# A change to a kernel

A Trainium2 kernel in raw Bass. Each change is traced through the code before it is run; then its result is given, and at the end why.

## The inputs

From the reference program:

~~~python
D_MODEL = 1024
BATCH = 1
SEQ = 512
DEPTH = 2
N_BRANCH = 4
MIX_W = D_MODEL // N_BRANCH
HEAD_DIM = 64
BLOCK = 128
A_HEADS = MIX_W // HEAD_DIM
A_KV = A_HEADS // 2
WINDOW = 128
B_HEADS = MIX_W // HEAD_DIM
B_KV = B_HEADS // 2
ROPE_THETA = 10000.0
GRID_W = 64
C_VDIM = HEAD_DIM
C_DIM = C_VDIM // 2
C_HEADS = MIX_W // C_VDIM
C_KV = C_HEADS // 2
D_HEADS = 4
D_KDIM = MIX_W // D_HEADS
D_VDIM = MIX_W // D_HEADS
CHUNK = 64
N_META = 16
FRONT = (-N_META) % BLOCK
META_END = FRONT + N_META
N_BUCKETS = 32
MAX_DIST = 128
D_FF = -(-(8 * D_MODEL) // (3 * 256)) * 256
RMS_EPS = 1e-6
MASK_VALUE = -1e30
F_FLOOR = 1e-30
IN_TOTAL = sum(IN_WIDTHS)
DEPTH_2 = 1
D_MIX = D_MODEL
D_ATTN = D_MIX // 2
N_Q_HEADS = D_ATTN // HEAD_DIM
N_KV_HEADS = 2
Q_PER_KV = N_Q_HEADS // N_KV_HEADS
BLOCK_2 = WINDOW
D_SSM = D_MIX - D_ATTN
SSM_GROUP = 16
N_SSM_GROUPS = D_SSM // SSM_GROUP
STATE = 64
D_KV = N_KV_HEADS * HEAD_DIM
D_IN = D_ATTN + 2 * D_KV + D_SSM
N_MOD = 9
EPS = 1e-6
def setup_inputs(seed=0):
    out = dict(first_inputs(seed))
    for name, value in second_inputs(seed + 1).items():
        if name != "x":
            out[name + "_2"] = value
    return out
def setup_inputs(seed=0):
    import zlib
    import numpy as np
    out = dict(_drawn_inputs(seed))
    spreads = {}
    factors = {'attn_sink': 8.0,
     'qk_norm_q': 8.0,
     'qk_norm_k': 8.0,
     'g_pre_ff1_2': 5.242,
     'g_post_ff1_2': 7.494,
     'g_pre_mix_2': 3.354,
     'g_post_mix_2': 4.084,
     'attn_sinks_2': 16.856,
     'ssm_a_re_2': 64.0,
     'ssm_a_im_2': 30.728,
     'ssm_log_step_2': 38.936,
     'ssm_b_re_2': 41.84,
     'ssm_b_im_2': 46.504,
     'ssm_c_re_2': 45.928,
     'ssm_c_im_2': 42.96,
     'ssm_b_glu_2': 22.33,
     'g_attn_out_2': 5.579,
     'g_ssm_out_2': 6.019,
     'g_pre_ff2_2': 5.651,
     'g_post_ff2_2': 8.0}
    for name, (base, spread) in spreads.items():
        noise = np.random.default_rng([zlib.crc32(name.encode()), seed]).standard_normal(out[name].shape)
        drawn = base * np.exp(spread * noise) if base else spread * noise
        out[name] = __import__('jax').numpy.asarray(drawn.astype(out[name].dtype))
    for name, factor in factors.items():
        out[name] = (out[name] * factor).astype(out[name].dtype)
    return out
~~~

## The kernel

This version passes the check below. Parts that the changes do not touch are left out, as marked.

~~~python
from contextlib import ExitStack
import numpy as np
import concourse.bass as bass
from concourse import mybir
F32 = mybir.dt.float32
F32R = mybir.dt.float32r
ALU = mybir.AluOpType
ACT = mybir.ActivationFunctionType
AX = mybir.AxisListType.X
P = 128
D = 1024
KT = D // P
META, SEQ = 16, 512
L = META + SEQ
# ... lines 15 to 17 left out
FT = DFF // P
EPS = 1e-6
# ... lines 20 to 22 left out
TILES = [(a, a + P) for a in range(META, L, P)] + [(0, META)]
NT = len(TILES)
CG = 256
FH = FT // 2
# ... lines 27 to 37 left out
ROWW = BIASW + P - 1
# ... lines 39 to 45 left out
def pack(parts):
    at, off = {}, 0
    for name, n in parts:
        at[name] = (off, off + n)
        off += n
    return at, off
PARAMS, NPAR = pack([("ln_mix", 16), ("ln_ffn", 16), ("ln_final", 8), ("sink", 8), ("bias_tab", 8),
# ... lines 53 to 59 left out
CONSTS, NCON = pack([("ident", P), ("mean1024", P), ("mean512", P),
# ... lines 61 to 63 left out
def constants():
# ... lines 65 to 80 left out
    for lev in range(NLEV):
        H, B = 1 << lev, 2 << lev
# ... lines 83 to 124 left out
    cut = np.cumsum([256, 128, 128, 256, 128, 128, 256, 128, 128, 256, 256, 256, 256, 256])
# ... lines 126 to 186 left out
    def __init__(self, n, terms, pieces, rows=P, loads=(), split=False):
        self.n, self.terms, self.pieces, self.rows, self.loads, self.split = n, terms, pieces, rows, loads, split
        self.buf, self.turn = n % NB, n // NB
class Load:
    def __init__(self, n, src, kts, cols=CG, s=None):
        self.n, self.src, self.kts, self.slot, self.turn, self.done = n, src, kts, n % NS, n // NS, None
        self.cols, self.s = cols, s
FULL = [(0, L // 2), (L // 2, L)]
TOKENS = [(META, L)]
def build(nc, ins, out_dram):
    with ExitStack() as ctx:
# ... lines 198 to 200 left out
        def rounded(name, place=None):
            at, cols = places[place or name]
# ... lines 203 to 207 left out
        H, U, Y = (t[:, :].rearrange("p (k c) -> p k c", k=KT) for t in (Ht, Ut, Yt))
# ... lines 209 to 213 left out
        cross = sb("cross", 256)
        X = sb("work", 14784)
        toep = sb("toep", 4 * BIASW + 4 * 384 + 4 * NT * META)
        T = sb("temps", KT * L)
        E = sb("extra", NT * 512)
# ... lines 219 to 221 left out
        PS = ctx.enter_context(nc.psum_tensor("acc", [P, 8, 512], F32))
# ... lines 223 to 230 left out
        mean = {D: part(con, CONSTS, "mean1024"), 512: part(con, CONSTS, "mean512")}
# ... lines 232 to 237 left out
        gain = lambda name, l=0: par[:, PARAMS[name][0] + 8 * l:PARAMS[name][0] + 8 * l + 8]
        at_small = [0]
        def cell(n):
            at_small[0] += n
            return small[:, at_small[0] - n:at_small[0]]
        negm, sums, rcp = (cell(16) for _ in range(3))
        cfac, esink = cell(8), cell(8)
        metamin, nsink, subg, halfg = cell(4), cell(8), cell(2), cell(2)
        stat6, zerocol = cell(6), cell(1)
        lamc, lamt = cell(2), cell(8)
        cact = cell(8)
        mod = cell(MODS)
        fold = cell(56)
# ... lines 251 to 256 stand in the diff
        LZ = X[:, z0:z0 + NT * 512].rearrange("p (t c) -> p t c", t=NT)
        VD = X[:, z0 + NT * 512:z0 + NT * 768].rearrange("p (t c) -> p t c", t=NT)
        base = z0 + NT * 768
        fm_tile = lambda i: X[:, base + i * L:base + (i + 1) * L]
# ... lines 261 to 267 left out
        MERGED, MERGEDR = (t[:, :].rearrange("p (k c) -> p k c", k=KT) for t in (T, TR))
        T8 = TR[:, 0:KT * L].rearrange("p (k c) -> p k c", k=KT)
        HIDH, HIDL = (XR[:, a * L:(a + FH) * L].rearrange("p (k c) -> p k c", k=FH) for a in (0, FH))
        xa = FT * L
        G = [X[:, xa + i * L:xa + (i + 1) * L] for i in range(2)]
        TMP = X[:, xa + 2 * L:xa + 3 * L]
        SQ = [X[:, xa + (3 + i) * L:xa + (4 + i) * L] for i in range(2)]
        RINV = X[:, xa + 5 * L:xa + 6 * L]
        CB = toep[:, 0:4 * BIASW].rearrange("p (h c) -> p h c", h=4)
# ... lines 277 to 280 left out
        PTM = cross[0:META, :].rearrange("p (i c) -> p i c", i=2)
# ... lines 282 to 299 left out
        GP = [toep[:, y0 + 2 * L + 264 * i:y0 + 2 * L + 264 * (i + 1)] for i in range(2)]
        GT = toep[:, y0 + 2 * L + 528:y0 + 2 * L + 792]
        AT = [toep[:, y0 + 2 * L + 792 + P * i:y0 + 2 * L + 792 + P * (i + 1)].rearrange("p (i t) -> p i t", i=2)
              for i in range(2)]
        AC = [cross[:, P * i:P * (i + 1)].rearrange("p (i t) -> p i t", i=2) for i in range(2)]
# ... lines 305 to 315 left out
        ADA = [E[:, 0:2048].rearrange("p (k c) -> p k c", k=KT), toep[:, y0:y0 + 2048].rearrange("p (k c) -> p k c", k=KT)]
        ADACC = [E[:, 2048 + 256 * i:2304 + 256 * i] for i in range(2)]
# ... lines 318 to 325 left out
        s0 = 9 * L + 512
        span = lambda t, a, n: t[:, a:a + n]
        pair_of = lambda t, a: [span(t, a + 512 * c, 512) for c in range(2)]
        pairs3 = lambda x: x.rearrange("p (i c) -> p i c", i=NPAIR)
# ... lines 330 to 335 stand in the diff
        STAGE = [span(toep, y0 + 1024 * i, 1024) for i in range(2)]
        SIDE = pair_of(toep, y0 + 2048)
        ssm_store = nc.dram_tensor("ssm_store", (3 * STEP, P, 1024), F32)
        BT = lambda j, c, q: span(T, 1024 * (STEP - 1 - j) + 512 * c + P * q, P)
        CA = lambda j, c: span(toep, 1024 * (j - 1) + 512 * c, 512)
        WAVE = lambda q, c: span(X, s0 + 1024 * q + 512 * c, 512)
        KD0 = s0 + 4096
        KD = lambda q, lag: span(X, KD0 + 512 * q + P * lag, P)
        MP = [span(X, xa + 512 * k, 512) for k in range(4)]
        WS, ZS = pair_of(toep, 4096), pair_of(X, xa + 2048)
        ZO = [pair_of(E, 1536), pair_of(Yt, 4 * L)]
        def level_product(eng, e, src, rows, lev, upper):
# ... lines 348 to 352 left out
            else:
                return None
            return eng.tensor_tensor(view(e[:, lev, :]), view(e[:, lev, :]), view(src), ALU.mult)
        names = []
# ... lines 357 to 363 stand in the diff
        names += """ada_summed mod_ready""".split()
        names += """rope_stats rope_ready rope_turned b_heads_ready marks_cleared""".split()
        names += """att_scores att_meta att_min att_es att_exp att_esink
            att_r att_mix att_turned att_pt att_ptm att_pv att_spread att_out y_ready
            c_squared c_stat c_stat_ready c_rooted c_spread c_ready""".split()
        names += """sums_rounded log_high log_low gate_floored dz_gate dz_log state_cleared g_sums g_exp g_kf g_query_x g_key_x g_z g_ez
            g_kz g_pairs g_masked g_at g_half g_o g_state g_unit state_ready o_squared o_stat o_stat_ready o_rooted
            o_spread o_scaled dmix_ready""".split()
        names += """u_shifted proj_full proj_read dt_ready ssm_args ssm_tanh ssm_sin ang_ready fc_ready ba_ready b_turned bt_staged ssm_made
            bt_loaded waves_loaded ca_loaded kd_cleared k_made kd_ready bu_ready bu_read scanned z_ready
            ssm_out ssm_y gelu_ready ssm_ready""".split()
        names += """vector_chain scalar_chain pool_chain out_stored""".split()
        S = {n: sem(n) for n in names}
# ... lines 377 to 386 left out
        def load(src, kts, split=False, cols=CG, at=None):
            loads.append(Load(len(loads), src, kts, cols, len(splits) if split else None))
            loads[-1].at = at
            if split:
                splits.append(loads[-1])
            return loads[-1]
        def job(terms, pieces, rows=P, use=(), split=False):
            jobs.append(Job(len(jobs), terms, pieces, rows, use, split))
            for ld in use:
                ld.done = (lin_full[jobs[-1].buf], jobs[-1].turn + 1)
# ... lines 397 to 399 left out
        def high(ld):
            if ld.at is not None:
                return ld.at.rearrange("p (k c) -> p k c", k=ld.kts)
# ... lines 403 to 406 left out
        def split_job(ld, rows, col, xs, pieces):
            w = lambda part, k: part[:, k, col:col + P]
            return job([(w(high(ld), k), w(low(ld), k), h, l) for k, (h, l) in zip(rows, xs)], pieces, use=[ld], split=True)
        def early(src, kts, cols):
            a = 1024 * (len(loads) % NS)
            return load(src, kts, split=True, cols=cols, at=TR[:, a:a + 1024])
        def fm_jobs(lds, rhs, pieces, halves=(0, 1), kts=None):
            made = []
            for half in halves:
                terms, k = [], 0
                for ld in lds:
                    for i in range(ld.kts if kts is None else kts):
                        terms.append((slot(ld)[:, i, half * P:half * P + P], rhs[:, k, :]))
                        k += 1
# ... lines 421 to 430 stand in the diff
        def parts(whole, low_part, high_part, ready, pieces, scale=1.0, gain=None, bias=None):
            marks = [(mark("x_high"), mark("x_low")) for _ in whole]
            return dict(whole=whole, low=low_part, high=high_part, ready=ready, pieces=pieces, scale=scale, gain=gain, bias=bias,
# ... lines 434 to 439 left out
        def ffn(n, high_part, wp, wd, pieces, signal, ada=False, scaled=None, bias=None):
            x = (parts(each(H), each(UR), each(high_part), n["ready"], pieces, gain=scaled) if scaled is not None else
                 parts(each(U), each(UR), each(high_part), n["done"], pieces, bias=bias))
            f = dict(norm=n, x=x, pairs=[], down=[[], []], pieces=pieces, signal=signal, scaled=scaled is not None)
            for half in range(2):
                for i in range(FH * half, FH * half + FH):
                    pair = [split_job(load(wp[i, c], KT, split=True, cols=P), range(KT), 0, tiles_of(f["x"], range(KT)),
                                      pieces) for c in range(2)]
                    f["pairs"].append(pair)
                    if ada and 2 <= i < 20:
                        ada_jobs.append(job(None, [(0, 2)]))
                        ada_jobs[-1].freed = mark("mod_ready")
                    pair[0].freed = mark("act_ready") if scaled is None else mark("gate_scaled")
                    pair[1].freed = mark("hidden_ready")
                for i in range(KT):
                    ld = load(wd[half, i], FH, split=True, cols=P)
                    f["down"][half].append(split_job(ld, range(FH), 0, [(HIDH[:, k, :], HIDL[:, k, :]) for k in range(FH)],
                                                     pieces))
                    f["down"][half][-1].freed = mark(signal)
            f["ready"] = [j.freed for j in f["down"][1]]
            return f
        layers = []
        x_there = [(x_loaded[k // 2], 16) for k in range(KT)]
        h_there = x_there
        for l in range(DEPTH):
# ... lines 465 to 504 left out
            for i in (FDQ, FDQ + 1, FDG, FDG + 1):
                a = 1024 * (i - FDQ)
                ld = load(ins["w_fm"][l, i], KT, split=True, cols=P, at=toep_r[:, a:a + 1024])
# ... lines 508 to 512 left out
            ly["xy"][3]["ready"] = [(S["dmix_ready"], l + 1)] * 2
            a, z = pieces[0][0], pieces[-1][1]
            ly["cuts"] = [(a, (a + z) // 2), ((a + z) // 2, z)]
            ly["gw"] = [load(ins["w_gb"][l, n, k], KT + 2, split=True, cols=P) for n in range(4) for k in range(KT)]
            for i, ld in enumerate(ly["gw"]):
                ld.done = (S["piece_branch"], NPIECE * l + 2 * i + 2)
# ... lines 519 to 521 left out
            for i in range(KT):
                ld = load(ins["w_out"][l, i], KT, split=True, cols=P)
                ly["out"].append(split_job(ld, range(KT), 0, tiles_of(ly["xm"], range(KT)), pieces))
            for j in ly["out"]:
                j.freed = mark("h_done")
            ly["norm_ffn"] = norm(H, [j.freed for j in ly["out"]], range(KT), pieces, None, total=fm_tile(3))
            ly["ffn"] = ffn(ly["norm_ffn"], YR, ins["w_pair"][l], ins["w_down"][l], pieces, "h_done", ada=True,
# ... lines 529 to 537 stand in the diff
        b2["u"] = []
        for i in range(6, 10):
            b2["u"] += fm_jobs([load(ins["w_in2"][i], KT, cols=P)], U, TOKENS, (0,))
        for j in b2["u"]:
            j.freed = mark("fm_ready")
        b2["qkv"] = [load(ins["w_in2"][i], KT, cols=P) for i in range(6)]
        for i, ld in enumerate(b2["qkv"]):
            ld.done = (S["proj_full"], i + 1)
        b2["glu"] = []
        for i in range(4):
            b2["glu"] += fm_jobs([load(ins["w_glu"][i], 4, cols=P)], UF3, TOKENS, (0,))
        for j in b2["glu"]:
            j.freed = mark("gate_ready")
        n_attn_ready, n_ssm_ready = [], [mark("ssm_ready") for _ in range(4)]
        b2["n_attn"] = norm(Y, n_attn_ready, range(4), TOKENS)
        b2["n_ssm"] = norm(Y, n_ssm_ready, range(4, 8), TOKENS)
        b2["x_out"] = parts(each(U), each(UR), each(T8), b2["n_attn"]["done"] + b2["n_ssm"]["done"], TOKENS)
        b2["out"] = []
        for i in range(KT):
            ld = load(ins["w_out2"][i], KT, split=True, cols=P)
            b2["out"].append(split_job(ld, range(KT), 0, tiles_of(b2["x_out"], range(KT)), TOKENS))
        for j in b2["out"]:
            j.freed = mark("f_done")
        b2["postmix"] = norm(Y, [j.freed for j in b2["out"]], range(KT), TOKENS, "h_done", total=TMP)
        b2["pre2"] = norm(H, b2["postmix"]["done"], range(KT), TOKENS)
        b2["ffn2"] = ffn(b2["pre2"], T8, ins["w2_pair"], ins["w2_down"], TOKENS, "f_done", bias=mod[:, 48:56])
        b2["post2"] = norm(Y, b2["ffn2"]["ready"], range(KT), TOKENS, "h_done", total=TMP)
# ... lines 565 to 579 left out
        def layer_attention(l, kind):
            q, k, v = {"A": (AQ, AK, TAV), "B": (BQ, BK, TBV), "C": (CQ, CK, TCV)}[kind]
            for t, (a, z) in enumerate(TILES[:NT - l]):
                rows, tiles = z - a, range(4)
                if kind == "A":
                    tiles = [0] if t == NT - 1 else range(max(t - 1, 0), min(t + 2, 4))
# ... lines 586 to 612 left out
        for ly in layers:
# ... lines 614 to 639 left out
        for ly in layers:
# ... lines 641 to 664 left out
        def two(ap, pieces):
            a, z = pieces[0][0], pieces[-1][1]
            return ap[:, a:z].rearrange("p (s c) -> p s c", s=len(pieces))
        def acc(j, pieces=None):
# ... lines 669 to 672 left out
        def done(eng, ld):
            eng.wait_ge(*ld.done)
# ... lines 675 to 686 left out
        def _(pool):
            chain = [0]
            def link(ins_):
                chain[0] += 1
                ins_.then_inc(S["pool_chain"], 1)
                pool.wait_ge(S["pool_chain"], chain[0])
# ... lines 693 to 710 left out
            def load_biases():
                for h in range(4):
                    at = lambda row: row * P * (ROWW + 1)
# ... lines 714 to 777 left out
            def residual_out(ready):
                for i in range(4):
                    wait(pool, ready[2 * i + 1])
                    pool.dma_start(h_store[:, 2 * i:2 * i + 2, :], H[:, 2 * i:2 * i + 2, :]).then_inc(S["h_stored"], 16)
# ... lines 782 to 788 left out
            def second_block():
# ... lines 790 to 806 left out
                nc.gpsimd.memset(span(X, KD0, 2048), 0.0).then_inc(S["kd_cleared"], 1)
# ... lines 808 to 823 left out
        def _(pe):
            mm, turn = nc.tensor.matmul, nc.tensor.transpose
            def split_lin(j, tiles=()):
# ... lines 827 to 830 left out
                for s, (a, z) in enumerate(j.pieces):
                    for i, (wh, wl, xh, xl) in enumerate(j.terms):
                        if s == 0 and tiles:
                            wait(pe, tiles[i])
# ... lines 835 to 856 left out
            def lin(j, tiles=()):
# ... lines 858 to 861 left out
                for s, (a, z) in enumerate(j.pieces):
                    for i, (w, x) in enumerate(j.terms):
                        if s == 0 and tiles:
                            wait(pe, tiles[i])
                        last = mm(PB[j.buf][0:j.rows, s, 0:z - a], w, x[:, a:z], start=i == 0,
                                  stop=i == len(j.terms) - 1)
                last.then_inc(lin_full[j.buf], 1)
            def mean_tile(n, i):
                x = SQ[i % 2]
                if i == 0 and n["n"]:
                    pe.wait_ge(S["mean_read"], n["n"])
                if i == 0 and n["total"] is not None:
                    x = n["total"]
                    pe.wait_ge(S["sq_used"], n["sq0"] + KT - 2)
                else:
                    pe.wait_ge(S["sq_ready"], n["sq0"] + i + 1)
                for s, (a, z) in enumerate(n["pieces"]):
                    last = mm(n["acc"][:, s, :], mean[P * len(n["tiles"])], x[:, a:z],
                              start=i == 0, stop=i == len(n["tiles"]) - 1)
                last.then_inc(S["sq_used"], 1)
# ... lines 882 to 887 stand in the diff
                        g, u = f["pairs"][i]
                        if ssm and i in TURN_AT:
                            turn_inputs(TURN_AT.index(i))
                        split_lin(g, f["x"]["is_low"] if i == 0 else ())
                        if i == 0 and f["scaled"]:
                            mean_square(f["norm"])
                        split_lin(u)
                        if ada is not None and 2 <= i < 20:
                            modulation(ada + i - 2)
                    for i, j in enumerate(f["down"][half]):
                        split_lin(j, [u.freed for _, u in f["pairs"][FH * half:FH * half + FH]] if i == 0 else ())
# ... lines 899 to 907 left out
            def modulation(i):
# ... lines 909 to 911 left out
                for half in range(2):
                    last = mm(PB[j.buf][:, 0, half:half + 1], ADACC[i % 2][:, half * P:half * P + P], onecol,
# ... lines 914 to 961 left out
            def values(c):
# ... lines 963 to 965 left out
                if i:
                    pe.wait_ge(S["att_r"], n + 1)
                    for m in range(2):
                        for j in range(2):
                            at = 4 * ((n - 1 + m) % 4) + (2 * j if c["kind"] == "C" else j)
# ... lines 971 to 1082 left out
            def linear_attention(ly):
                l = ly["l"]
                tiles = list(enumerate(TILES))
# ... lines 1086 to 1212 left out
            def bias_rows():
                pe.wait_ge(S["start_loaded"], 48)
                pe.wait_ge(S["params_loaded"], 16)
                for j in bias_jobs:
                    if j.n >= NB:
                        wait(pe, jobs[j.n - NB].freed)
                    for w, x in j.terms:
                        mm(PS[0:8, 2 * j.buf, 0:389], w, x, start=True, stop=True).then_inc(lin_full[j.buf], 1)
            pe.wait_ge(S["means_loaded"], 16)
            def first_block():
                for ly in layers:
                    l = ly["l"]
                    mean_square(ly["norm"])
# ... lines 1226 to 1234 left out
                        pe.wait_ge(S["consts_loaded"], 16)
                    attention(ly["C"][0], ly["B"][1], turns=ly["B"][0], l=l)
                    linear_attention(ly)
                    staged_lin(ly["out"][0:2], ly["xm"])
# ... lines 1239 to 1248 stand in the diff
                mean_square(b2["premix"])
                for i, j in enumerate(b2["u"]):
                    lin(j, [(S["u_shifted"], k + 1) for k in range(KT)] if i == 0 else ())
                wait(pe, b2["u"][-1].freed)
# ... lines 1253 to 1259 left out
                mean_square(b2["n_attn"])
                mean_square(b2["n_ssm"])
                for i, j in enumerate(b2["out"]):
                    split_lin(j, b2["x_out"]["is_low"] if i == 0 else ())
                mean_square(b2["postmix"])
                mean_square(b2["pre2"])
                ffn(b2["ffn2"])
                mean_square(b2["post2"])
# ... lines 1268 to 1342 left out
        def _(act):
            A = nc.scalar.activation
            def square(n, i):
                a, z = n["pieces"][0][0], n["pieces"][-1][1]
                kept = n["total"] is not None
                used = n["sq0"] + (max(i - 2, 0) if kept else i - 1)
                if used > 0:
                    act.wait_ge(S["sq_used"], used)
                wait(act, n["ready"][i])
# ... lines 1352 to 1361 stand in the diff
                root(n, rinv_used)
            def empty(j, dst, name, func=ACT.Copy, **kw):
                full(act, j)
                return A(dst, acc(j), func, **kw).then_inc(S[name], 1)
            def high_weights(ld):
                act.wait_ge(w_ready[ld.slot], 16 * (ld.turn + 1))
                if ld.s >= NHIGH and ld.at is None:
                    done(act, splits[ld.s - NHIGH])
                A(high(ld), slot(ld), ACT.Copy).then_inc(S["w_high"], 1)
            def advance(ld):
                done(act, ld)
                if ld.n + 2 < len(loads) and loads[ld.n + 2].s is not None:
                    high_weights(loads[ld.n + 2])
            def high_tile(p, k):
                if p["ready"]:
                    wait(act, p["ready"][k])
                x, xh = (two(p[n][k], p["pieces"]) for n in ("whole", "high"))
                if p["bias"] is not None:
                    A(xh, x, ACT.Identity, bias=p["bias"][:, k:k + 1]).then_inc(S["x_high"], 1)
                else:
                    A(xh, x, ACT.Copy, scale=p["scale"] if p["gain"] is None else p["gain"][:, k:k + 1]
# ... lines 1383 to 1404 left out
            def ffn(f, then=None, ssm=False):
                if f["scaled"]:
                    root(f["norm"])
                else:
                    high_tiles(f["x"])
                for half in range(2):
                    for i in range(FH * half, FH * half + FH):
                        g, u = f["pairs"][i]
                        if f["scaled"]:
                            gate = two(G[i % 2], f["pieces"])
                            wait(act, g.freed)
                            A(gate, gate, ACT.Silu).then_inc(S["silu_ready"], 1)
                        else:
                            if i >= 2:
                                wait(act, f["pairs"][i - 2][1].freed)
                            empty(g, two(G[i % 2], f["pieces"]), "act_ready", ACT.Silu)
                        advance(g.loads[0])
                        if ssm:
                            ssm_step(i)
                        advance(u.loads[0])
                    for i, j in enumerate(f["down"][half]):
                        advance(j.loads[0])
                        if half:
                            square(then, i)
# ... lines 1429 to 1454 left out
            def copy_heads(l, t):
                dst = X[:, base + 10 * L:base + 12 * L].rearrange("p (b c) -> p b c", b=2)
# ... lines 1457 to 1465 left out
            def copy_fill(f):
                act.wait_ge(S["fill_full"], f["n"] + 1)
                if f["tokens"]:
                    a, z = TILES[f["t"]]
                    c = CG * (f["group"] - 3)
                    dst = VD[0:z - a, f["t"], :] if f["group"] == 2 else TMt[0:z - a, f["t"], c:c + CG]
                    A(dst, PS[0:z - a, 7, 0:CG], ACT.Copy).then_inc(S["fill_read"], 1)
# ... lines 1473 to 1586 left out
            def forget_logs(l, log):
                for t, (a, z) in enumerate(TILES):
# ... lines 1589 to 1592 left out
                    else:
                        act.wait_ge(S["gate_floored"], NT * l + t + 1)
                        A(x, x, ACT.Sqrt).then_inc(S["dz_gate"], 1)
            def start_exp():
                act.wait_ge(S["lb_shift"], 1)
                lbv = st[:, START["lb"][0]:START["lb"][1]]
                A(lbv, lbv, ACT.Exp).then_inc(S["lb_exp"], 1)
            def start_lambda():
# ... lines 1601 to 1607 stand in the diff
                    if l == 0:
                        squares(ly["norm"])
                        for ld in ly["w"][0:3]:
                            high_weights(ld)
                    else:
                        high_weights(ly["w"][2])
                        root(ly["norm"])
                        act.wait_ge(S["h_stored"], 64)
                    high_tiles(ly["xu"])
                    for i, j in enumerate(ly["fm"]):
                        source = (FAQ, FAQ + 1, FCQ, FCQ + 1, FAK, FCK)[i]
                        if source == FCK:
                            full(act, j)
                            act.wait_ge(S["marks_cleared"], 2)
                            for g in range(4):
                                r = slice(32 * g, 32 * g + 32)
                                A(MKC[r, META * g:META * g + META], acc(j)[r, 0, 0:META], ACT.Copy)
                        empty(j, two(fm_dest[source], FULL), "fm_ready", scale=fm_scale[source])
# ... lines 1626 to 1631 left out
                    for i, t, j in ly["tm"]:
                        full(act, j)
                        acc_t, c = PB[j.buf][0:j.rows, 0, 0:CG], CG * (i % 3)
                        if i < 2:
                            A(KTM[0:j.rows, t, c:c + CG], acc_t, ACT.Sigmoid, scale=-1.0)
                            A(LZ[0:j.rows, t, c:c + CG], acc_t, ACT.Sigmoid).then_inc(S["tm_ready"], 1)
# ... lines 1638 to 1645 left out
                        A(TMt[0:j.rows, t, TAV:TAV + CG], acc_t, ACT.Copy).then_inc(S["tm_ready"], 1)
# ... lines 1647 to 1652 left out
                    high_tile(ly["xm"], KT - 1)
                    high_weights(ly["out"][1].loads[0])
                    for i, j in enumerate(ly["out"]):
                        advance(j.loads[0])
# ... lines 1657 to 1666 stand in the diff
                for k in range(KT):
                    wait(act, b2["premix"]["done"][k])
                    x = U[:, k, META:L]
                    A(x, x, ACT.Identity, bias=mod[:, 24 + k:25 + k]).then_inc(S["u_shifted"], 1)
                for i, j in enumerate(b2["u"]):
                    empty(j, UF[i][:, META:L].unsqueeze(1), "fm_ready")
# ... lines 1673 to 1696 left out
                for i, j in enumerate(b2["glu"]):
                    if i >= 2:
                        act.wait_ge(S["ssm_ready"], i - 1)
                    empty(j, two(G[i % 2], TOKENS), "gate_ready", ACT.Sigmoid, bias=pp("b_glu")[:, i:i + 1])
                for j in b2["out"][0:2]:
                    high_weights(j.loads[0])
                squares(b2["n_attn"])
                squares(b2["n_ssm"], b2["n_attn"]["done"][-1])
# ... lines 1705 to 1708 left out
                root(b2["postmix"])
                squares(b2["pre2"])
                ffn(b2["ffn2"], b2["post2"])
                root(b2["post2"])
            first_block()
        @block.vector
        def _(dve):
            V = nc.vector
            chain = [0]
            def link(ins_):
                chain[0] += 1
                ins_.then_inc(S["vector_chain"], 1)
# ... lines 1721 to 1743 stand in the diff
                    ins_.then_inc(S[n["signal"]], 1)
                    if split is not None and i:
                        low_tile(split, i - 1)
                if split is not None:
                    low_tile(split, KT - 1)
            def low_tile(p, k):
                wait(dve, p["is_high"][k])
                x, xh, xl = (two(p[n][k], p["pieces"]) for n in ("whole", "high", "low"))
                if p["gain"] is not None:
                    V.scalar_tensor_tensor(out=xl, in0=x, scalar=p["gain"][:, k:k + 1], in1=xh, op0=ALU.mult,
                                           op1=ALU.subtract).then_inc(S["x_low"], 1)
                elif p["bias"] is not None:
                    V.scalar_tensor_tensor(out=xl, in0=x, scalar=p["bias"][:, k:k + 1], in1=xh, op0=ALU.add,
# ... lines 1757 to 1768 left out
            def advance(ld):
                if ld.n + 2 < len(loads) and loads[ld.n + 2].s is not None:
                    low_weights(loads[ld.n + 2])
            def added(n, g):
                a, z = rinv(n)
                for i, k in enumerate(n["tiles"]):
                    link(V.scalar_tensor_tensor(out=n["src"][:, k, a:z], in0=n["src"][:, k, a:z],
                                                scalar=g[:, i:i + 1], in1=RINV[:, a:z], op0=ALU.mult, op1=ALU.mult))
# ... lines 1777 to 1783 stand in the diff
                for i, (g, u) in enumerate(f["pairs"]):
                    part_of = lambda x: two(x[:, i % FH, :], f["pieces"])
                    hidden = two(G[i % 2], f["pieces"])
                    if f["scaled"]:
                        up = two(TMP, f["pieces"])
                        full(dve, g)
                        V.tensor_tensor(hidden, acc(g), scale, ALU.mult).then_inc(S["gate_scaled"], 1)
                        advance(g.loads[0])
                        full(dve, u)
                        link(V.tensor_tensor(up, acc(u), scale, ALU.mult))
# ... lines 1794 to 1796 left out
                    else:
                        wait(dve, g.freed)
                        advance(g.loads[0])
                        full(dve, u)
                        link(V.tensor_tensor(hidden, acc(u), hidden, ALU.mult))
                    link(V.tensor_copy(part_of(HIDH), hidden))
# ... lines 1803 to 1808 stand in the diff
                        modulation(ada + i)
                    if ada is not None and 2 <= i < 20:
                        m = ada + i - 2
                        full(dve, ada_jobs[m])
                        V.tensor_tensor(mod[:, 2 * m:2 * m + 2], acc(ada_jobs[m])[:, 0, :],
                                        part(par, PARAMS, "b_ada")[:, 2 * m:2 * m + 2], ALU.add
# ... lines 1815 to 1823 stand in the diff
                            ins_ = V.tensor_tensor(dst, dst, acc(j), ALU.add)
                        else:
                            ins_ = V.tensor_copy(dst, acc(j))
                        ins_.then_inc(S[f["signal"]], 1)
                        advance(j.loads[0])
            def modulation(i):
# ... lines 1830 to 1832 left out
                dst = ADACC[i % 2]
                link(V.tensor_scalar(dst, ADA[i % 2][:, 0, :], cact[:, 0:1], None, ALU.mult))
                for k in range(1, KT):
                    ins_ = V.scalar_tensor_tensor(out=dst, in0=ADA[i % 2][:, k, :], scalar=cact[:, k:k + 1], in1=dst,
# ... lines 1837 to 1842 left out
            def rope_stats(l, t):
# ... lines 1844 to 1851 left out
                V.tensor_scalar(stat6[0:n, :], stat6[0:n, :], 1.0 / HD, EPS, ALU.mult, ALU.add).then_inc(S["stat_ready"], 1)
# ... lines 1853 to 1867 left out
            def minima(c, g):
                n, rows, x = c["n"], c["rows"], c["cells"][g]
                i, kept = 4 * (n % 4) + g, SB[0:rows, c["kept"] + g, :]
                at = META if c["marked"] else 0
# ... lines 1872 to 1881 left out
            def meta_scores(c):
                n, rows, k = c["n"], c["rows"], len(c["cells"])
                out = SB[0:rows, c["kept"]:c["kept"] + k, 0:META]
                if c["kind"] == "C":
                    a, i = c["group"]["a"], c["i"]
                    for j in range(2):
                        bias = CB[0:rows, i + 2 * j, 512 - a:512 - a + META].unsqueeze(1).to_broadcast([rows, 2, META])
# ... lines 1889 to 1984 left out
            def forget_gates(l, w):
                if l:
                    link(V.tensor_scalar(OM, lb1[:, :], -1.0, 1.0, ALU.mult, ALU.add))
                for t, (a, e) in enumerate(TILES):
                    n = e - a
                    f, k = LZ[0:n, t, :], KTM[0:n, t, :]
                    dve.wait_ge(S["tm_ready"], 3 * NT * l + NT + t + 1)
# ... lines 1992 to 2007 left out
            def merge(ly, q):
# ... lines 2009 to 2012 left out
                gp, acc_b, dst, gt = GP[q % 2][:, 0:z - a], PS[:, 7, 0:z - a], MERGED[:, k, a:z], GT[:, 0:z - a]
# ... lines 2014 to 2018 left out
                else:
# ... lines 2020 to 2024 left out
                    V.tensor_tensor(dst, dst, gt, ALU.add).then_inc(S["piece_added"], 1)
# ... lines 2026 to 2029 left out
            def linear_attention(ly):
# ... lines 2031 to 2133 left out
                for q in range(NPIECE - 16, NPIECE):
                    merge(ly, q)
                    k = (q - (NPIECE - 16) - 5) // 2
                    if q % 2 and k >= 0:
# ... lines 2138 to 2143 stand in the diff
                dve.wait_ge(S["row_ready"], 3)
                V.tensor_tensor(rowM, rowA[0:4, :], st[0:4, START["band"][0]:START["band"][1]], ALU.add
                                ).then_inc(S["masked_row_ready"], 1)
                lbv = st[:, START["lb"][0]:START["lb"][1]].rearrange("p (d l c) -> p d l c", d=2, l=2)
# ... lines 2148 to 2176 left out
            def folded():
                dve.wait_ge(S["params2_loaded"], 32)
                dve.wait_ge(S["mod_ready"], MODS // 2)
                for i, (name, m, half) in enumerate((("pre1", 1, 0), ("post1", 2, 1), ("premix", 4, 0),
                                                     ("postmix", 5, 2), ("pre2", 7, 0), ("post2", 8, 1))):
                    f, s = fold[:, 8 * i:8 * i + 8], mod[:, 8 * m:8 * m + 8]
                    if half == 0:
                        link(V.scalar_tensor_tensor(out=f, in0=s, scalar=1.0, in1=pp(name), op0=ALU.add, op1=ALU.mult))
                    else:
                        link(V.scalar_tensor_tensor(out=f, in0=s, scalar=0.5 if half == 1 else 1.0, in1=pp(name),
                                                    op0=ALU.mult, op1=ALU.mult))
            shift = lambda m: mod[:, 8 * m:8 * m + 8]
            fg = lambda i: fold[:, 8 * i:8 * i + 8]
            def reduced(dst, src, n, cosine=False):
                if cosine:
                    link(V.tensor_scalar(dst, src, PI / 2, None, ALU.add))
                    src = dst
# ... lines 2194 to 2244 left out
            def rotated(out, re, im, pr, pi, signal, conjugate=False):
# ... lines 2246 to 2257 left out
                last.then_inc(signal, 1)
# ... lines 2259 to 2371 left out
            def first_block():
                for ly in layers:
# ... lines 2374 to 2376 left out
                    normed(ly["norm"], gain("ln_mix", l), U)
# ... lines 2378 to 2395 left out
                    for k, j in enumerate(ly["out"]):
                        if k:
                            low_tile(ly["ffn"]["x"], k - 1)
                            summed(ly["norm_ffn"], k - 1)
                        full(dve, j)
                        if k == 0:
                            dve.wait_ge(S["h_back"], 64 * (l + 1))
                        V.tensor_tensor(two(H[:, k, :], ly["pieces"]), two(H[:, k, :], ly["pieces"]), acc(j), ALU.add
# ... lines 2404 to 2413 stand in the diff
                state_space()
                link(V.tensor_scalar(nsink, pp("sink2"), -1.0, None, ALU.mult))
                attention(*att2)
                for i, j in enumerate(b2["glu"]):
# ... lines 2418 to 2422 left out
                normed(b2["n_attn"], pp("g_attn"), U)
                a = b2["n_ssm"]
                normed(a, pp("g_ssm"), U)
                low_tiles(b2["x_out"])
                for k, j in enumerate(b2["out"]):
                    summed(b2["postmix"], k - 1)
                    full(dve, j)
                    V.tensor_copy(two(Y[:, k, :], TOKENS), acc(j)).then_inc(S["f_done"], 1)
                    advance(j.loads[0])
                added(b2["postmix"], fg(3))
                normed(b2["pre2"], fg(4), U, split=b2["ffn2"]["x"])
                ffn(b2["ffn2"], b2["post2"])
                added(b2["post2"], fg(5))
            first_block()
        @block.sync
        def _(sp):
            head = CONSTS["cos"][0]
            sp.dma_start(con[:, 0:head], ins["consts"][:, 0:head]).then_inc(S["means_loaded"], 16)
            for i in range(4):
                sp.dma_start(H[:, 2 * i:2 * i + 2, :], ins["x"][:, 2 * i:2 * i + 2, :]).then_inc(x_loaded[i], 16)
            sp.dma_start(par[:, :], ins["params"]).then_inc(S["params_loaded"], 16)
            for ld in loads:
# ... lines 2445 to 2451 left out
                sp.dma_start(ring[:, ld.slot * SLOT:ld.slot * SLOT + ld.kts * ld.cols],
                             ld.src.rearrange("p k c -> p (k c)")).then_inc(w_ready[ld.slot], 16)
            for i in range(4):
                wait(sp, b2["post2"]["done"][2 * i + 1])
                sp.dma_start(out_dram[:, 2 * i:2 * i + 2, :], H[:, 2 * i:2 * i + 2, META:L]).then_inc(S["out_stored"], 16)
# ... lines 2457 to 2467 left out
~~~

## The check

Each version is built for the chip and then run in the instruction-level simulator with its race detector on. The run must end, and the outputs must be finite and agree with the reference within bounds. A version can fail by a data race, a semaphore race, a deadlock, NaN or inf, wrong values, a read of memory that it has not written, or a refusal by the build. The simulator fills memory that was never written with NaN and refuses most reads of bytes that still belong to an earlier tile.

## Change 1, to the kernel above

~~~diff
--- before.py
+++ after.py
@@ -251,6 +251,8 @@
         neghalf, epsc = cell(1), cell(1)
         onecol = cell(1)
         ostat = cell(20)
+        weight, joined = cell(8), cell(8)
+        epsq = cell(1)
         dec = [cell(2) for _ in range(2)]
         TMt = X[:, 0:NT * TW].rearrange("p (t c) -> p t c", t=NT)
         z0 = NT * TW
@@ -330,6 +332,7 @@
         sc = {n: span(lb1, 16 * i, 16) for i, n in enumerate(
             """rho theta dt zr zi half n tanh exp sin1 cos1 sinh a_sin1 a_cos1 a_sinh t1 t2 t3 em1 cr ci thq rho4
             p1r p1i p2r p2i p3r p3i p4r p4i""".split())}
+        TOTALW, RFINAL, LASTW = span(E, 0, L), span(E, L, L), cross[:, 0:P]
         BBAR, CRE, CIMN = pair_of(E, 0), pp("c_re"), span(E, 1024, 512)
         FC = [span(E, 1536, 256), span(E, 1792, 256), span(E, 2048, 128), span(E, 2176, 128)]
         FN = span(E, 2304, 256)
@@ -357,7 +360,7 @@
         names += """means_loaded params_loaded start_loaded consts_loaded params2_loaded row_ready masked_row_ready line_stored row_spread toep_loaded
             constants_set start_used lb_shift lb_exp lam_dots lam_exp cact_ready""".split()
         names += """sq_ready sq_used mean_read rinv_ready stat_ready stat_rooted gate_scaled silu_ready""".split()
-        names += """u_ready h_done f_done fm_ready tm_ready gate_ready act_ready
+        names += """weights_made joint_mean u_ready h_done f_done fm_ready tm_ready gate_ready act_ready
             hidden_ready""".split()
         names += """fill_full fill_gate fill_read h_stored h_back""".split()
         names += """x_high x_low w_high w_low piece_full piece_branch piece_gate piece_read piece_added""".split()
@@ -421,10 +424,11 @@
                 made.append(job(terms, pieces, use=lds))
             return made
         norms = []
-        def norm(src, ready, tiles, pieces, signal="u_ready", total=None):
+        def norm(src, ready, tiles, pieces, signal="u_ready", total=None, bank=6, squared=True, inverse=None):
             n = dict(total=total, n=len(norms), src=src, ready=ready, tiles=tiles, pieces=pieces,
-                     acc=PS[:, 6:6 + len(pieces), 0:pieces[0][1] - pieces[0][0]],
-                     sq0=sum(len(m["tiles"]) for m in norms), signal=signal)
+                     acc=PS[:, bank:bank + len(pieces), 0:pieces[0][1] - pieces[0][0]],
+                     sq0=sum(len(m["tiles"]) for m in norms if m["squared"]), signal=signal, squared=squared,
+                     inverse=RINV if inverse is None else inverse)
             n["done"] = [mark(signal) for _ in tiles] if signal else None
             norms.append(n)
             return n
@@ -529,9 +533,9 @@
                             scaled=gain("ln_ffn", l))
             h_there = ly["ffn"]["ready"]
             layers.append(ly)
-        norm_final = norm(H, h_there, range(KT), TOKENS, "h_done", total=TMP)
         b2 = {}
-        b2["pre1"] = norm(H, norm_final["done"], range(KT), TOKENS)
+        b2["pre1"] = norm(H, h_there, range(KT), TOKENS, total=TOTALW, squared=False)
+        norm_final = norm(H, h_there, range(KT), TOKENS, "h_done", total=TMP, bank=7, inverse=RFINAL)
         b2["ffn1"] = ffn(b2["pre1"], T8, ins["w1_pair"], ins["w1_down"], TOKENS, "f_done", bias=mod[:, 0:8])
         b2["post1"] = norm(Y, b2["ffn1"]["ready"], range(KT), TOKENS, "h_done", total=TMP)
         b2["premix"] = norm(H, b2["post1"]["done"], range(KT), TOKENS)
@@ -882,6 +886,17 @@
             def mean_square(n):
                 for i in range(len(n["tiles"])) if n["total"] is None else (0, KT - 1):
                     mean_tile(n, i)
+            def joint_means(own, weighted):
+                a, z = own["pieces"][0]
+                pe.wait_ge(S["mean_read"], weighted["n"])
+                pe.wait_ge(S["weights_made"], 1)
+                pe.wait_ge(S["sq_used"], own["sq0"] + KT - 2)
+                mm(weighted["acc"][:, 0, :], mean[D], weighted["total"][:, a:z], start=True, stop=False)
+                mm(own["acc"][:, 0, :], mean[D], own["total"][:, a:z], start=True, stop=False).then_inc(S["sq_used"], 1)
+                pe.wait_ge(S["sq_ready"], own["sq0"] + KT)
+                x = SQ[(KT - 1) % 2][:, a:z]
+                mm(weighted["acc"][:, 0, :], LASTW, x, start=False, stop=True).then_inc(S["joint_mean"], 1)
+                mm(own["acc"][:, 0, :], mean[D], x, start=False, stop=True).then_inc(S["sq_used"], 1)
             def ffn(f, ada=None, ssm=False):
                 for half in range(2):
                     for i in range(FH * half, FH * half + FH):
@@ -1239,10 +1254,10 @@
                     for j in ly["out"][2:]:
                         split_lin(j)
                     ffn(ly["ffn"], ada=18 * l)
-                mean_square(norm_final)
+                joint_means(norm_final, b2["pre1"])
                 second_block()
             def second_block():
-                mean_square(b2["pre1"])
+                pe.wait_ge(S["mean_read"], norm_final["n"] + 1)
                 ffn(b2["ffn1"], ssm=True)
                 pe.wait_ge(S["bt_staged"], 2 * STEP)
                 mean_square(b2["post1"])
@@ -1352,10 +1367,14 @@
                 x = n["total"] if kept and i == 0 else SQ[i % 2]
                 A(x[:, a:z], n["src"][:, n["tiles"][i], a:z], ACT.Square).then_inc(S["sq_ready"], 1)
             def root(n, rinv_used=None):
-                act.wait_ge(S["sq_used"], n["sq0"] + len(n["tiles"]))
+                if n["squared"]:
+                    act.wait_ge(S["sq_used"], n["sq0"] + len(n["tiles"]))
+                else:
+                    act.wait_ge(S["joint_mean"], 1)
                 if rinv_used:
                     wait(act, rinv_used)
-                A(two(RINV, n["pieces"]), n["acc"], ACT.Sqrt, bias=epsc).then_inc(S["mean_read"], 1)
+                A(two(n["inverse"], n["pieces"]), n["acc"], ACT.Sqrt, bias=epsc if n["squared"] else epsq
+                  ).then_inc(S["mean_read"], 1)
             def squares(n, rinv_used=None):
                 for i in range(len(n["tiles"])):
                     square(n, i)
@@ -1601,7 +1620,7 @@
                 act.wait_ge(S["lam_dots"], 1)
                 A(lamt[:, 4:8], lamt[:, 0:4], ACT.Exp).then_inc(S["lam_exp"], 1)
                 A(cact, part(par, PARAMS, "c_cols"), ACT.Silu).then_inc(S["cact_ready"], 1)
-            act.wait_ge(S["constants_set"], 3)
+            act.wait_ge(S["constants_set"], 4)
             def first_block():
                 for ly in layers:
                     l = ly["l"]
@@ -1657,10 +1676,10 @@
                         high_tile(ly["ffn"]["x"], i)
                         square(ly["norm_ffn"], i)
                     ffn(ly["ffn"], layers[1]["norm"] if l == 0 else norm_final)
+                root(b2["pre1"])
                 root(norm_final)
                 act.wait_ge(S["params2_loaded"], 32)
                 A(sc["dt"], pp("step"), ACT.Exp).then_inc(S["dt_ready"], 1)
-                squares(b2["pre1"])
                 ffn(b2["ffn1"], b2["post1"], ssm=True)
                 root(b2["post1"])
                 squares(b2["premix"])
@@ -1721,23 +1740,33 @@
                 dve.wait_ge(S["vector_chain"], chain[0])
             def rinv(n):
                 dve.wait_ge(S["mean_read"], n["n"] + 1)
-                r = two(RINV, n["pieces"])
+                r = two(n["inverse"], n["pieces"])
                 V.reciprocal(r, r).then_inc(S["rinv_ready"], 1)
                 dve.wait_ge(S["rinv_ready"], n["n"] + 1)
                 return n["pieces"][0][0], n["pieces"][-1][1]
-            def summed(n, i):
+            def summed(n, i, weighted=None):
                 if 1 <= i < KT - 1:
                     a, z = n["pieces"][0][0], n["pieces"][-1][1]
                     dve.wait_ge(S["sq_ready"], n["sq0"] + i + 1)
                     if i > 1:
                         dve.wait_ge(S["sq_used"], n["sq0"] + i - 1)
+                    if weighted is not None:
+                        w = weighted["total"][:, a:z]
+                        if i == 1:
+                            link(V.tensor_scalar(w, n["total"][:, a:z], weight[:, 0:1], None, ALU.mult))
+                        V.scalar_tensor_tensor(out=w, in0=SQ[i % 2][:, a:z], scalar=weight[:, i:i + 1], in1=w,
+                                               op0=ALU.mult, op1=ALU.add)
                     V.tensor_tensor(n["total"][:, a:z], n["total"][:, a:z], SQ[i % 2][:, a:z], ALU.add
                                     ).then_inc(S["sq_used"], 1)
             def normed(n, g, dst, shift=None, split=None):
-                a, z = rinv(n)
-                for i, k in enumerate(n["tiles"]):
+                rinv(n)
+                normed_tiles(n, g, dst, range(len(n["tiles"])), shift, split)
+            def normed_tiles(n, g, dst, at, shift=None, split=None):
+                a, z = n["pieces"][0][0], n["pieces"][-1][1]
+                for i in at:
+                    k = n["tiles"][i]
                     ins_ = V.scalar_tensor_tensor(out=dst[:, k, a:z], in0=n["src"][:, k, a:z], scalar=g[:, i:i + 1],
-                                                  in1=RINV[:, a:z], op0=ALU.mult, op1=ALU.mult)
+                                                  in1=n["inverse"][:, a:z], op0=ALU.mult, op1=ALU.mult)
                     if shift is not None:
                         link(ins_)
                         ins_ = V.tensor_scalar(dst[:, k, a:z], dst[:, k, a:z], shift[:, i:i + 1], None, ALU.add)
@@ -1777,7 +1806,13 @@
                     V.tensor_tensor(H[:, k, a:z], H[:, k, a:z], n["src"][:, k, a:z], ALU.add
                                     ).then_inc(S[n["signal"]], 1)
             made_silu = [0]
-            def ffn(f, then, ada=None, l=0, ssm=False):
+            def joint_weights():
+                g = gain("ln_final")
+                link(V.tensor_tensor(weight, g, g, ALU.mult))
+                link(V.tensor_scalar(weight, weight, EPS, None, ALU.add))
+                link(V.tensor_tensor(joined, fg(0), g, ALU.mult))
+                V.tensor_scalar(LASTW, mean[D], weight[:, KT - 1:KT], None, ALU.mult).then_inc(S["weights_made"], 1)
+            def ffn(f, then, ada=None, l=0, ssm=False, weighted=None):
                 if f["scaled"]:
                     rinv(f["norm"])
                 scale = two(RINV, f["pieces"])
@@ -1803,6 +1838,10 @@
                     V.tensor_tensor(part_of(HIDL), hidden, part_of(HIDH), ALU.subtract
                                     ).then_inc(S["hidden_ready"], 1)
                     advance(u.loads[0])
+                    if ssm and i == 0:
+                        rinv(norm_final)
+                    if ssm and 0 < i < 5:
+                        normed_tiles(norm_final, gain("ln_final"), H, range(2 * i - 2, 2 * i))
                     if ssm:
                         ssm_step(i)
                     if ada is not None and i < 18:
@@ -1815,9 +1854,12 @@
                                         ).then_inc(S["mod_ready"], 1)
                     if i % FH < FH - 1:
                         continue
+                    if i >= FH and weighted is not None:
+                        folded()
+                        joint_weights()
                     for k, j in enumerate(f["down"][i // FH]):
                         if i >= FH:
-                            summed(then, k - 1)
+                            summed(then, k - 1, weighted)
                         full(dve, j)
                         dst = two((H if f["signal"] == "h_done" else Y)[:, k, :], f["pieces"])
                         if f["signal"] == "h_done" or i >= FH:
@@ -2138,6 +2180,7 @@
                         low_tile(ly["xm"], k)
             V.memset(onecol, 1.0).then_inc(S["constants_set"], 1)
             V.memset(epsc, EPS).then_inc(S["constants_set"], 1)
+            V.memset(epsq, EPS * EPS).then_inc(S["constants_set"], 1)
             V.memset(zerocol, 0.0).then_inc(S["constants_set"], 1)
             def start(w):
                 dve.wait_ge(S["start_loaded"], 48)
@@ -2404,10 +2447,9 @@
                                         ).then_inc(S["h_done"], 1)
                         advance(j.loads[0])
                     low_tile(ly["ffn"]["x"], KT - 1)
-                    ffn(ly["ffn"], layers[1]["norm"] if l == 0 else norm_final, ada=18 * l, l=l)
-                normed(norm_final, gain("ln_final"), H)
-                folded()
-                normed(b2["pre1"], fg(0), U, split=b2["ffn1"]["x"])
+                    ffn(ly["ffn"], layers[1]["norm"] if l == 0 else norm_final, ada=18 * l, l=l,
+                        weighted=b2["pre1"] if l else None)
+                normed(b2["pre1"], joined, U, split=b2["ffn1"]["x"])
                 ffn(b2["ffn1"], b2["post1"], ssm=True)
                 added(b2["post1"], fg(1))
                 normed(b2["premix"], fg(2), U)
~~~

### Trace

1. Diff, hunk by hunk.
   - `weight`, `joined`, `epsq` take 17 more columns of `small`.
   - `TOTALW` = E columns 0..528, `RFINAL` = E 528..1056, `LASTW` = `cross[:, 0:128]`.
   - Semaphores `weights_made` and `joint_mean` are new.
   - `norm` gains `bank`, `squared`, `inverse`; `sq0` counts only squared norms.
   - `pre1` is now created before `norm_final`; it uses bank 6, `norm_final` uses bank 7.
   - PE: `joint_means` replaces two `mean_square` calls, and a `mean_read` wait opens the second block.
   - ACT: `root` branches on `squared`; the `constants_set` wait goes from 3 to 4; `squares(pre1)` goes.
   - DVE: `summed` also keeps a weighted sum; `folded` and `joint_weights` move into layer 1's FFN; the final normalisation of H moves into ffn1 pairs 0 to 4.

2. Algebra. With r² = 1/(ms+eps), pre1 of H·r·g is H·r·g·fold/sqrt(r²·mean(H²g²)+eps). Dividing through by r gives H·g·fold/sqrt(mean(H²g²)+eps·ms+eps²), which is mean(H²(g²+eps))+eps². `weight` is g·g+EPS, `epsq` is `EPS * EPS`, and `joined` is fg(0)·g. The values agree, and the later `bias=mod[:, 0:8]` is untouched.

3. Weighted sum by hand. At i=1, `w` becomes total·weight[0] under `link`, then SQ[1]·weight[1] is added. At i=2 the wait `sq_used >= sq0+1` sits before the next read of `w`; that increment is on the tensor_tensor issued after the previous write of `w` on the same FIFO engine. At i=6 `sq_used` reaches sq0+6. Tile 7 comes through `LASTW` = mean·weight[7], scaled along the contraction partition, which is the right axis of the stationary operand. All eight tiles are counted once. Both reads of SQ precede the increment that lets ACT reuse the slot.

4. Semaphore counts. PE waits sq0+6, its second matmul makes 7, and its last makes 8. `root(norm_final)` asks for sq0+8. `post1` has sq0 equal to norm_final's plus 8, because pre1 adds nothing to it. ACT runs `root(pre1)` before `root(norm_final)`, and DVE runs `rinv(pre1)` before `rinv(norm_final)`, so `mean_read` and `rinv_ready` follow the new `n` order. `u_ready` marks belong to pre1 and `h_done` marks to norm_final, each still in DVE order.

5. Could the two open accumulation groups clear each other? The Trainium skill's page on PSUM says `first_mm` clears the bits of one 2 KiB bank. TOKENS is one piece of 512 fp32, exactly one bank, and the groups sit in banks 6 and 7. `pe.wait_ge(S["mean_read"], weighted["n"])` makes the preceding norm be read first. ACT's read of bank 6 follows `joint_mean`, when PE touches only bank 7.

6. Is E free for `TOTALW`? ADA[0] covers E 0:2048. DVE calls `modulation(ada + i)` only for i<18, and the weighted sums begin at i=21 (FT=22), later on the same queue. All 36 adapters have then been consumed, so no printed ADA load is outstanding. ACT writes `RFINAL` only after `sq_used` reports the DVE sums. That ordering is transitive.

7. Does `folded` hang in its new place? It waits `mod_ready >= 36`. The increments come from DVE's own m = ada+i-2, whose last, i=19, is 35, so 36 are made before i=21. The `params2_loaded` wait depends on a DMA whose issue line is left out; nothing printed ties that load to a later DVE step. `folded` and `fg` are defined lower in the same function, before `first_block()` runs.

8. `LASTW` in `cross`: earlier users are `PTM` and `AC` in attention. DVE reaches i=21 after full waits on w_out and FFN jobs that PE issued after linear attention, so PE's reads are over. PE reads `LASTW` after `weights_made`.

9. Is RINV overwritten too soon? Layer 1's FFN multiplies by `scale = two(RINV, ...)` on DVE through i=21. ACT's write of pre1's root follows `joint_mean`, which follows `sq_used` from later DVE work. The FFN's low parts in UR are finished with too: PE issues `joint_means` after the FFN, and matmuls complete in order.

10. Deferred H. `normed(b2["pre1"], joined, U, ...)` reads raw H on DVE before any in-place scaling. ffn1 pair 0 does `rinv(norm_final)`; pairs 1 to 4 do tiles 0-1, 2-3, 4-5, 6-7, eight in all. The printed next use of H is `added(b2["post1"], ...)`, after all 22 pairs on the same engine with many `link` waits between. ACT no longer waits for norm_final's done, yet its next H reads, the premix squares, wait for post1's marks.

11. Does the SSM overwrite `RFINAL`? BBAR covers E 0:1024 and CIMN E 1024:1536, and RFINAL spans 528:1056, so both overlap. The last read is pair 4, before `ssm_step(4)`. The writers inside `ssm_step` are left out. `fc_ready` and `ba_ready` come late in the list of SSM signals, which suggests BBAR is built after several steps, but CIMN's writer cannot be dated. This is the riskiest spot.

12. `constants_set`: onecol, epsc, epsq, zerocol make four increments, and ACT waits for 4, so `epsq` is written before use. Cells printed add to 260 columns before and 277 after; the size of `small` is left out, so that sum cannot be closed.

13. Operand rules: the new DVE instructions are fp32 in SBUF with [P,1] scalars; the new matmuls read fp32 SBUF into PSUM; Sqrt takes a [P,1] bias. These match forms the kernel already uses.

14. Weighing: every chain that can be followed closes, and the algebra is exact. The riskiest access is the `RFINAL` read in pairs 1 to 4 over BBAR and CIMN bytes; the line that bounds it is `if ssm and 0 < i < 5`, placed before `ssm_step(i)`, and a clash there would be a race or wrong values. The `small` width and the params2 load are lesser doubts. A pass is expected.

Verdict before the run: it passes the check (chance of passing: 71 in 100).

### Result

The version passed the check. It also gave the right result on a Trainium2 chip.

## Why change 1 passed

A near version deadlocked:

~~~text
DeadlockException: Deadlock detected!
simulate(): machine quiescent with 29 timeline(s) still parked — deadlock:
  core 0 I-17641: parked on SemWait { wait: SyncWait { sync_type: semaphore, id: 119, ant_name: Some("mean_read"), wait_mode: sem_ge_imm, wait_value: Some(6), wait_reg: None }, receive_overhead_ns: 12 }
  core 0 I-25108: parked on SemWait { wait: SyncWait { sync_type: semaphore, id: 118, ant_name: Some("sq_used"), wait_mode: sem_ge_imm, wait_value: Some(40), wait_reg: None }, receive_overhead_ns: 8 }
[cut]
~~~

From that version to this one:

~~~diff
--- before.py
+++ after.py
@@ -893,5 +893,5 @@
                 pe.wait_ge(S["sq_used"], own["sq0"] + KT - 2)
                 mm(weighted["acc"][:, 0, :], mean[D], weighted["total"][:, a:z], start=True, stop=False)
-                mm(own["acc"][:, 0, :], mean[D], own["total"][:, a:z], start=True, stop=False)
+                mm(own["acc"][:, 0, :], mean[D], own["total"][:, a:z], start=True, stop=False).then_inc(S["sq_used"], 1)
                 pe.wait_ge(S["sq_ready"], own["sq0"] + KT)
                 x = SQ[(KT - 1) % 2][:, a:z]
~~~

The count that could most easily break is `sq_used` for `norm_final`. The new `root` still waits for `n["sq0"] + len(n["tiles"])`. Four squared norms precede it, so `sq0` is 32 and the target is 40, the value in the message.

The increments come from two engines. `summed` on DVE gives one for each of i = 1 to 6, reaching 38. `joint_means` on PE must supply two. The matmul over `own["total"]` carries `.then_inc(S["sq_used"], 1)`, making 39, and the closing matmul over `x` makes 40.

The near version lacked the first of these, so `sq_used` stopped at 39. The park on 40 is `root(norm_final)` on ACT. `root(pre1)` had needed only `joint_mean`, so `mean_read` stood at 5. The message does not name the engine of the park on `mean_read` 6, but among the printed waits it fits PE's `pe.wait_ge(S["mean_read"], norm_final["n"] + 1)`. DVE's `rinv(norm_final)` asks for the same value but is not reached: `normed(b2["pre1"], ...)` before it stops in `low_tile`, which waits for high parts that ACT writes only after `root(norm_final)`.

The deciding rule comes from the code: the increments for a squared norm must add up to its tile count, although for `norm_final` PE issues only two mean steps. The weighted group stays out of that count because pre1 is built with `squared=False` and signals `joint_mean` instead.

The trace in hindsight. Step 4 decided it: "PE waits sq0+6, its second matmul makes 7, and its last makes 8" is the exact count the near version missed by one.

Step 11 is false where it says `fc_ready` and `ba_ready` "come late in the list of SSM signals". They are 9th and 10th of 27, and list order does not date a write anyway.

Steps 7, 11 and 12 leaned on left-out lines: the params2 load, the body of `ssm_step` and the width of `small`. The passing build and simulator run settle these for the checker, and the right result on the chip shows no harm from them there.

To carry over. When a change replaces a loop that signals per tile with hand-written matmuls, add up every engine's increments of that semaphore and compare the total with each waiter's formula.
